# A change to a kernel

A Trainium2 kernel in Tile for eight cores. Each change is traced through the code before it is run; then its result is given, and at the end why.

## The inputs

From the reference program:

~~~python
D_MODEL = 1024
BATCH = 1
SEQ = 1024
DEPTH = 1
GRID_W = 64
CTX_LEN = 256
N_MIXERS = 2
M_HEADS = 4
M_DV = D_MODEL // M_HEADS
M_DK = M_DV // 2
M_CHUNK = 128
M_PROJ = 2 * M_HEADS * M_DK + 2 * M_HEADS * M_DV + 4 * M_HEADS
F_GROUPS = 8
F_GROUP_DIM = D_MODEL // F_GROUPS
FFN_DIM = 2816
CONV_W = 3
EPS = 1e-6
kernel_name = "hybrid_mlstm_fourier_dit_block"
_drawn_inputs = setup_float32
def setup_float32(seed: int = 0) -> dict:
    key = jax.random.key(0)
    ks = jax.random.split(key, 24)
    D, F = D_MODEL, FFN_DIM
    NA = (DEPTH + N_MIXERS - 1) // N_MIXERS
    NB = DEPTH // N_MIXERS
    nrm = jax.random.normal
    x = nrm(ks[0], (BATCH, SEQ, D), jnp.float32)
    c = nrm(ks[1], (BATCH, D), jnp.float32)
    ctx = nrm(ks[2], (BATCH, CTX_LEN, D), jnp.float32)
    c_ctx = nrm(ks[3], (D,), jnp.float32)
    ada_w = nrm(ks[4], (DEPTH, D, 6 * D), jnp.float32) * D ** -0.5
    ada_b = 0.02 * nrm(ks[5], (DEPTH, 6 * D), jnp.float32)
    pre_mix_g = 1.0 + 0.05 * nrm(ks[6], (DEPTH, D), jnp.float32)
    post_mix_g = 1.0 + 0.05 * nrm(ks[7], (DEPTH, D), jnp.float32)
    pre_ffn_g = 1.0 + 0.05 * nrm(ks[8], (DEPTH, D), jnp.float32)
    post_ffn_g = 1.0 + 0.05 * nrm(ks[9], (DEPTH, D), jnp.float32)
    ffn_up_w = nrm(ks[10], (DEPTH, D, 2 * F), jnp.float32) * D ** -0.5
    ffn_conv_w = nrm(ks[11], (DEPTH, CONV_W, F), jnp.float32) * CONV_W ** -0.5
    ffn_conv_b = 0.02 * nrm(ks[12], (DEPTH, F), jnp.float32)
    ffn_down_w = nrm(ks[13], (DEPTH, F, D), jnp.float32) * F ** -0.5
    m_in_w = nrm(ks[14], (NA, D, M_PROJ), jnp.float32) * D ** -0.5
    lin_b = 0.02 * nrm(ks[15], (NA, M_PROJ - 4 * M_HEADS), jnp.float32)
    f_base = jnp.linspace(3.0, 6.0, M_HEADS, dtype=jnp.float32)
    gn = 0.1 * nrm(ks[16], (NA, 4, M_HEADS), jnp.float32)
    gate_b = gn + jnp.stack([jnp.zeros_like(f_base), f_base, jnp.zeros_like(f_base), f_base])[None]
    m_in_b = jnp.concatenate([lin_b, gate_b.reshape(NA, 4 * M_HEADS)], axis=-1)
    m_norm_g = 1.0 + 0.05 * nrm(ks[17], (NA, M_HEADS * M_DV), jnp.float32)
    m_out_w = nrm(ks[18], (NA, M_HEADS * M_DV, D), jnp.float32) * (M_HEADS * M_DV) ** -0.5
    f_out_w = nrm(ks[19], (NB, D, D), jnp.float32) * D ** -0.5
    f_out_b = 0.02 * nrm(ks[20], (NB, D), jnp.float32)
    return {"x": x, "c": c, "ctx": ctx, "c_ctx": c_ctx,
            "ada_w": ada_w, "ada_b": ada_b,
            "pre_mix_g": pre_mix_g, "post_mix_g": post_mix_g,
            "pre_ffn_g": pre_ffn_g, "post_ffn_g": post_ffn_g,
            "ffn_up_w": ffn_up_w, "ffn_conv_w": ffn_conv_w, "ffn_conv_b": ffn_conv_b,
            "ffn_down_w": ffn_down_w,
            "m_in_w": m_in_w, "m_in_b": m_in_b, "m_norm_g": m_norm_g, "m_out_w": m_out_w,
            "f_out_w": f_out_w, "f_out_b": f_out_b}
def setup_float32(seed=0):
    import zlib
    import numpy as np
    out = dict(_drawn_inputs(seed))
    spreads = {}
    factors = {'ffn_conv_b': 7.751}
    for name, (base, spread) in spreads.items():
        noise = np.random.default_rng([zlib.crc32(name.encode()), seed]).standard_normal(out[name].shape)
        drawn = base * np.exp(spread * noise) if base else spread * noise
        out[name] = __import__('jax').numpy.asarray(drawn.astype(out[name].dtype))
    for name, factor in factors.items():
        out[name] = (out[name] * factor).astype(out[name].dtype)
    return out
def setup_inputs():
    return {k: jnp.asarray(v).astype(jnp.bfloat16) for k, v in setup_float32(0).items()}
~~~

## The kernel

This version passes the check below. Parts that the changes do not touch are left out, as marked.

~~~python
import concourse.bass as bass
from concourse import libnrt, mybir
AX = ("core_a", "core_b", "hbm")
BF = mybir.dt.bfloat16
F32 = mybir.dt.float32
ACT = mybir.ActivationFunctionType
ALU = mybir.AluOpType
AXX = mybir.AxisListType.X
EPS = 1e-6
NEG = -1e30
def input_shard_spec():
    return {
        "c": (None, AX),
        "c_ctx": (AX,),
        "ada_w": (None, AX, None),
    }
def kernel(tc, ins, outs):
    nc = tc.nc
    out = outs[0]
    V, S, G, T = nc.vector, nc.scalar, nc.gpsimd, nc.tensor
    ds = bass.ds
    pid = nc.partition_id()
    hd = pid // 2
    par = pid % 2
    partner = hd * 2 + par * (-1) + 1
    x, ctx = ins["x"], ins["ctx"]
    w_in, b_in = ins["m_in_w"], ins["m_in_b"]
    with tc.sbuf_pool(name="sb", bufs=1) as sb, tc.sbuf_pool(name="wk", bufs=4) as wk, tc.psum_pool(
        name="ps", bufs=6
    ) as psp, tc.psum_pool(name="pacc", bufs=1) as pacc:
        def ps(shape, dtype=F32):
            return psp.tile(shape, dtype, name="ps", tag="ps")
        def st(shape, dtype, name, tag=None):
            return sb.tile(shape, dtype, name=name, tag=tag or name)
        S.preload_act_table_set("natural_log_exp_and_others")
        sync_dep = mybir.DependencyInfo(mybir.DependencyClass.Sync, mybir.DependencyReason.DATA)
        def after(ins_, first):
            tc.add_manual_dep(ins_.ins, first.ins.name, sync_dep, reason="hold")
            return ins_
        c2 = st([128, 2], BF, "c2")
        G.dma_start(out=c2[:, 0:1], in_=ins["c"][0].unsqueeze(1))
        G.dma_start(out=c2[:, 1:2], in_=ins["c_ctx"][:].unsqueeze(1))
        adaw = st([128, 6144], BF, "adaw")
        nc.sync.dma_start(out=adaw[:, 0:2048], in_=ins["ada_w"][0, :, 0:2048])
        xx = [st([128, 2, 2, 1024], BF, f"xx{n}", tag=f"w{n}") for n in range(3)]
        xt = [xx[i // 2][:, 0, i % 2] for i in range(6)]
        xs = [xx[i // 2][:, 1, i % 2] for i in range(6)]
        for i in range(4):
            nc.sync.dma_start(
                out=xt[2 + i], in_=x[0, ds(128 * i + par * (512 + 128 * (3 - 2 * i)), 128), :]
            )
        for i in range(2):
            nc.sync.dma_start(out=xt[i], in_=ctx[0, ds(128 * i + par * (128 * (1 - 2 * i)), 128), :])
        vr = st([56, 128], BF, "vr")
        vr1 = st([28, 128], BF, "vr1")
        vr2 = st([88, 128], BF, "vr2")
        def rows(ap):
            return ap.rearrange("(a b) -> a b", b=128)
        S.dma_start(out=vr[0:48, :], in_=rows(ins["ada_b"][0]))
        S.dma_start(out=vr[48:56, :], in_=rows(ins["pre_mix_g"][0]))
        idf = st([128, 128], F32, "idf")
        G.memset(idf[:], 1.0)
        G.affine_select(out=idf[:], in_=idf[:], compare_op=ALU.is_equal, fill=0.0, base=0, pattern=[[-1, 128]], channel_multiplier=1)
        idb = st([128, 128], BF, "idb")
        G.tensor_copy(idb[:], idf[:])
        nidb = st([128, 128], BF, "nidb")
# ... lines 67 to 74 left out
        brow = st([1, 516], BF, "brow")
        b16 = st([1, 16], BF, "b16")
        G.dma_start(out=b16[:], in_=b_in[0:1, 3072:3088])
        G.dma_start(out=brow[:, 0:256], in_=b_in[0:1, ds(hd * 256 + 1024, 256)])
        G.dma_start(out=brow[:, 260:516], in_=b_in[0:1, ds(hd * 256 + 2048, 256)])
        G.dma_start(out=vr1[26:27, :], in_=b_in[0:1, ds(hd * 128, 128)])
        G.dma_start(out=vr1[27:28, :], in_=b_in[0:1, ds(hd * 128 + 512, 128)])
        for row, name in [(0, "pre_ffn_g"), (8, "post_mix_g"), (16, "post_ffn_g")]:
            G.dma_start(out=vr1[row : row + 8, :], in_=rows(ins[name][0]))
        G.dma_start(out=vr1[24:26, :], in_=rows(ins["m_norm_g"][0, ds(hd * 256, 256)]))
# ... lines 85 to 90 left out
        G.tensor_copy(tri[:], stk[:, ds(par, 2), :])
        G.tensor_scalar(out=msk[:], in0=tri[:], scalar1=-1.0, scalar2=-NEG, op0=ALU.add, op1=ALU.mult)
        def rsq(o, i, scale):
            G.tensor_scalar(out=o, in0=i, scalar1=scale, scalar2=EPS, op0=ALU.mult, op1=ALU.add)
            G.tensor_tensor(o, o, mhalf[:, 0 : o.shape[1]], op=ALU.pow)
        epsc = st([128, 1], F32, "epsc")
        V.memset(epsc[:], EPS)
        def rsa(o, i, scale):
            S.activation(o, i, ACT.Ln, scale=scale, bias=epsc[:])
            return S.activation(o, o, ACT.Exp, scale=-0.5)
        w3 = w_in[0].rearrange("(k p) n -> p k n", p=128)
        gw16 = st([128, 8, 16], BF, "gw16")
        wkk = st([128, 8, 128], BF, "wkk")
        wq = st([128, 8, 128], BF, "wq")
        wv = st([128, 8, 260], BF, "wv")
        wo = st([128, 8, 256], BF, "wo")
        wout = [st([128, 4, 1024], BF, f"wout{i}", tag=f"w{9 + i}") for i in range(2)]
        xr = st([128, 1024], BF, "xr")
        u3 = ins["ffn_up_w"][0].rearrange("(k p) n -> p k n", p=128)
        d3 = ins["ffn_down_w"][0].rearrange("(f p) n -> p f n", p=128)
# ... lines 111 to 114 left out
        slots = [f"w{i}" for i in (0, 1, 2, 3, 4, 5, 6, 7, 8, 9, 10, 0, 1, 2, 3, 4, 5)]
        fw = {}
        def load(n, gate=None):
            kind, q = pieces[n]
            t = st([128, 4096], BF, f"fw{n}", tag=slots[n])
            if kind == "u":
                v = t[:].rearrange("p (a k n) -> p a k n", a=2, k=8)
                d = [nc.sync.dma_start(out=v[:, a], in_=u3[:, :, a * 2816 + q * 256 : a * 2816 + q * 256 + 256]) for a in range(2)]
            else:
                v = t[:].rearrange("p (f n) -> p f n", n=1024)
                d = [
                    nc.sync.dma_start(out=v[:, 2 * h : 2 * h + 2], in_=d3[:, 4 * q + 2 * h : 4 * q + 2 * h + 2, :])
                    for h in range(2 if q < 5 else 1)
                ]
            if gate is not None:
                for i in d:
                    after(i, gate)
            fw[(kind, q)] = v
        adas = st([128, 96], F32, "adas")
        adr1 = st([128, 8, 32], F32, "adr1")
        adr2 = st([128, 8, 64], F32, "adr2")
        mx = st([128, 2], F32, "mx")
        mall = st([128, 8, 2], F32, "mall")
        stx = st([128, 258], BF, "stx")
        stall = st([128, 8, 258], BF, "stall")
        yT = st([128, 2, 512], BF, "yT")
        yall = st([128, 2, 8, 64], BF, "yall")
        fin = [st([128, 512], BF, f"fin{h}") for h in range(2)]
        fa = [st([128, 8, 512], BF, f"fa{h}") for h in range(2)]
        with tc.collective(
            replica_groups=[list(range(8))],
            shared_outs=[adr1[:], adr2[:], mall[:], stall[:], yall[:], fa[0][:], fa[1][:]],
            sems=7,
        ) as cc:
            sems = list(cc.sems)
            def bcast(o, i, **kw):
                s = sems.pop(0)
                inc = cc.remote_dma_broadcast_einops(o, i, remote_sem=s, **kw)
                cc.wait_inc(s, inc, acquire=[o])
# ... lines 154 to 160 left out
            for ct in range(16):
                T.matmul(pa[:, 2 * ct : 2 * ct + 2], lhsT=adaw[:, ct * 128 : (ct + 1) * 128], rhs=csil[:], start=True, stop=True)
            ad1 = V.tensor_copy(adas[:, 0:32], pa[:, 0:32])
            bcast(adr1[:], adas[:, 0:32], repeat="R p f -> S p R f")
            def held(**kw):
                after(nc.sync.dma_start(**kw), ad1)
            held(out=gw16[:], in_=w3[:, :, 3072:3088])
            held(out=wv[:, :, 0:256], in_=w3[:, :, ds(hd * 256 + 1024, 256)])
            held(out=wq[:], in_=w3[:, :, ds(hd * 128, 128)])
            held(out=wkk[:], in_=w3[:, :, ds(hd * 128 + 512, 128)])
            held(out=wo[:], in_=w3[:, :, ds(hd * 256 + 2048, 256)])
            held(out=adaw[:, 2048:6144], in_=ins["ada_w"][0, :, 2048:6144])
            held(out=vr2[0:66, :], in_=ins["ffn_conv_w"][0].rearrange("j (a b) -> (j a) b", b=128))
            held(out=vr2[66:88, :], in_=rows(ins["ffn_conv_b"][0]))
            wo3 = ins["m_out_w"][0].rearrange("(k p) n -> p k n", p=128)
            for i in range(2):
                held(out=wout[i][:], in_=wo3[:, 4 * i : 4 * i + 4, :])
            held(out=xr[0:64, :], in_=x[0, ds(pid * 64, 64), :])
            held(out=xr[64:128, :], in_=x[0, ds(hd * (-128) + par * 64 + 896, 64), :])
            for n in range(3):
                load(n, ad1)
            pv = ps([128, 84], BF)
            T.transpose(pv[:, 0:56], vr[:], idb[0:56, 0:56])
            vt = st([128, 84], F32, "vt")
            S.copy(vt[:, 0:56], pv[:, 0:56])
            b16v = b16[:].rearrange("p (g h) -> p g h", h=4)
            G.tensor_copy(brow[:, 256:258].unsqueeze(2), b16v[:, ds(par * 2, 2), ds(hd, 1)])
            G.tensor_copy(brow[:, 258:260].unsqueeze(2), b16v[:, ds(par * (-2) + 2, 2), ds(hd, 1)])
            pb = ps([128, 260])
            T.matmul(pb[:], lhsT=onesb[:], rhs=brow[:, 0:260], start=True, stop=True)
            bb = st([128, 260], F32, "bb")
            S.copy(bb[:], pb[:])
            def warm(n, rhs):
                p = ps([128, 512])
                for _ in range(n):
                    T.matmul(p[:, 0 : rhs.shape[1]], lhsT=idb[:], rhs=rhs, start=True, stop=True)
            warm(20, nidb[:])
            ss = st([128, 6], F32, "ss")
# ... lines 199 to 202 left out
            for n, i in enumerate(order):
                if n % 2 == 0:
                    S.activation(junk[:], xt[i], ACT.Square, accum_out=ss[:, i : i + 1])
                else:
# ... lines 207 to 209 left out
                    for q in (lo, lo + 1):
                        if lo == 0:
                            S.activation(xs[q], xt[q], ACT.Copy, scale=rs[:, q : q + 1])
                        else:
                            V.tensor_scalar_mul(xs[q], xt[q], rs[:, q : q + 1])
            ptx = [ps([128, 2, 512], BF) for _ in range(4)]
            for i in range(4):
                for k in range(8):
                    T.transpose(ptx[k // 2][:, k % 2, i * 128 : (i + 1) * 128], xs[2 + i][:, k * 128 : (k + 1) * 128], idb[:])
            ptc = [pacc.tile([128, 4, 256], BF, name="ptc", tag=f"acc{i}") for i in range(2)]
# ... lines 220 to 233 left out
            hxT = st([128, 8, 768], BF, "hxT")
            def affine(o, i, a, b, act):
                if act:
                    return S.activation(o, i, ACT.Identity, scale=a, bias=b)
                else:
                    return V.tensor_scalar(out=o, in0=i, scalar1=a, scalar2=b, op0=ALU.mult, op1=ALU.add)
# ... lines 240 to 249 left out
            vv = st([128, 6, 257], BF, "vv")
            V.memset(vv[:, :, 256:257], 1.0)
            def vmm(p, i, k):
                T.matmul(p[:], lhsT=hxT[:, k, i * 128 : (i + 1) * 128], rhs=wv[:, k, :], start=(k == 0), stop=(k == 7))
            def vevac(p, i):
                V.tensor_tensor(lz[:, :, i], p[:, 256:258], bb[:, 256:258], op=ALU.add)
                if i >= 2:
                    V.tensor_tensor(lz[:, :, 11 - i], p[:, 258:260], bb[:, 258:260], op=ALU.add)
                V.tensor_tensor(vv[:, i, 0:256], p[:, 0:256], bb[:, 0:256], op=ALU.add)
            p0, p1 = ps([128, 260]), ps([128, 260])
            for k in kk:
# ... lines 261 to 269 left out
            V.tensor_copy(vt[:, 56:84], pv1[:])
            V.tensor_scalar_mul(ng[:], vt[:, 80:82], 0.5)
            qT = st([128, 512], BF, "qT")
            kT = st([128, 768], BF, "kT")
            sg = st([128, 4, 256], F32, "sg")
            def oproj(j):
                p = ps([128, 256])
                T.matmul(p[:], lhsT=onesb[:], rhs=brow[:, 260:516], start=True, stop=False)
                for k in range(8):
                    T.matmul(p[:], lhsT=hxT[:, k, 256 + j * 128 : 384 + j * 128], rhs=wo[:, k, :], start=False, stop=(k == 7))
                return S.activation(sg[:, j, :], p[:], ACT.Tanh, scale=0.5)
# ... lines 281 to 284 left out
            with tc.issue_after(ln.ins):
                S.preload_act_table_set("exp_and_others")
            V.scalar_tensor_tensor(lf[:], in0=z, scalar=0.0, in1=lf[:], op0=ALU.min, op1=ALU.subtract)
            ex = st([128, 12], F32, "ex")
            V.memset(ex[:], 0.0)
# ... lines 290 to 309 left out
            oproj(0)
# ... lines 311 to 314 left out
            dm = st([128, 8], F32, "dm")
            def diag(d):
                pd = ps([128, 4, 128])
                for j in range(4):
                    col = 2 + j if d == 0 else 6 + j
                    T.matmul(pd[:, j, :], lhsT=ab[:, col : col + 1].to_broadcast([128, 128]), rhs=idb[:], start=True, stop=False)
                    T.matmul(pd[:, j, :], lhsT=idb[:], rhs=msk[:, 1 - d, :], start=False, stop=True)
                V.tensor_reduce(out=dm[:, 4 * d : 4 * d + 4], in_=pd[:], axis=AXX, op=ALU.max)
            diag(0)
            diag(1)
            pm = ps([128, 10])
            T.matmul(pm[:], lhsT=tm[:].to_broadcast([10, 128]), rhs=idf[0:10, 0:10], start=True, stop=True)
            pk = ps([128, 512])
            for k in range(8):
                T.matmul(pk[:], lhsT=wkk[:, k, :], rhs=hxT[:, k, 256:768], start=(k == 0), stop=(k == 7))
            S.activation(kT[:, 256:768], pk[:], ACT.Identity, bias=vt[:, 83:84])
# ... lines 331 to 334 left out
            oproj(1)
            tms = st([128, 10], F32, "tms")
            V.tensor_copy(tms[:], pm[:])
            rm = st([128, 12], F32, "rm")
            G.memset(rm[:, 0:1], 0.0)
            G.memset(rm[:, 7:8], NEG)
# ... lines 341 to 349 left out
            M = st([128, 8], F32, "M")
# ... lines 351 to 358 left out
            vt2 = st([128, 88], F32, "vt2")
            def ada_cols():
                V.tensor_reduce(out=mod[:, 16:48, :].rearrange("p a b -> p (a b)"), in_=adr2[:].rearrange("p r f -> p f r"), axis=AXX, op=ALU.add)
                V.tensor_tensor(mv[:], mod[:, 16:48, 0], vt[:, 16:48], op=ALU.add)
                V.scalar_tensor_tensor(A2[:], in0=mv[:, 16:24], scalar=1.0, in1=vt[:, 56:64], op0=ALU.add, op1=ALU.mult)
                V.tensor_tensor(pgc[:, 0, :], mv[:, 0:8], vt[:, 64:72], op=ALU.mult)
                V.tensor_tensor(pgc[:, 1, :], mv[:, 24:32], vt[:, 72:80], op=ALU.mult)
            def ada_rows():
                for a in range(2):
                    for hf in range(2):
                        p = ps([128, 4, 128])
                        for k in range(4):
                            kx = hf * 4 + k
                            T.matmul(p[:, k, :], lhsT=pgc[:, a, kx : kx + 1].to_broadcast([128, 128]), rhs=idb[:], start=True, stop=True)
                        S.copy(pgb[:, a, hf * 512 : (hf + 1) * 512], p[:].rearrange("p a b -> p (a b)"))
                p = ps([128, 88], BF)
                T.transpose(p[:], vr2[:], idb[0:88, 0:88])
                S.copy(vt2[:], p[:])
            Pall = st([128, 10, 512], BF, "Pall", tag="adaw")
            Pn = [Pall[:, i] for i in range(6)]
            Pf = [Pall[:, 6 + i] for i in range(4)]
            def brow_mm(p, j, col, d, masked):
                T.matmul(p[:, j * 128 : (j + 1) * 128], lhsT=Mb[:, col : col + 1].to_broadcast([128, 128]), rhs=nidb[:], start=True, stop=not masked)
                if masked:
                    T.matmul(p[:, j * 128 : (j + 1) * 128], lhsT=idb[:], rhs=msk[:, d, :], start=False, stop=True)
            def score(i):
                pS = ps([128, 512])
                T.matmul(pS[:], lhsT=kT[:, i * 128 : (i + 1) * 128], rhs=qT[:], start=True, stop=True)
                return pS
            def near(i, pS, p):
                lo = max(0, i - 2) * 128
                E = wk.tile([128, 512], F32, name="E", tag="E")
                S.activation(E[:, lo:], p[:, lo:], ACT.Exp, bias=a10[:, i : i + 1])
                V.tensor_tensor(Pn[i][:, lo:], pS[:, lo:], E[:, lo:], op=ALU.mult)
# ... lines 393 to 397 left out
            pkk = pacc.tile([128, 6, 128], BF, name="pkk", tag="acc0")
# ... lines 399 to 403 left out
            pa2 = ps([128, 64])
            for ct in range(32):
                T.matmul(pa2[:, 2 * ct : 2 * ct + 2], lhsT=adaw[:, (16 + ct) * 128 : (17 + ct) * 128], rhs=csil[:], start=True, stop=True)
            S.copy(adas[:, 32:96], pa2[:])
            bcast(adr2[:], adas[:, 32:96], repeat="R p f -> S p R f")
            pc = pacc.tile([128, 257], F32, name="pc", tag="acc1")
            for i in range(6):
                T.matmul(pc[:], lhsT=kw[:, i, :], rhs=vv[:, i, :], start=(i == 0), stop=(i == 5))
            sx = V.tensor_copy(stx[:, 0:257], pc[:])
            G.memset(stx[:, 257:258], 0.0)
            bcast(stall[:], stx[:], repeat="R p f -> S p R f")
            for n in range(3, 7):
                load(n, sx)
# ... lines 417 to 421 left out
            for o in range(4):
# ... lines 423 to 427 left out
                p = ps([128, 512])
# ... lines 429 to 431 left out
                E = wk.tile([128, 512], F32, name="E", tag="E")
                S.activation(E[:, :hi], p[:, :hi], ACT.Exp, bias=a10[:, 9 - o : 10 - o])
                V.tensor_tensor(Pf[o][:, :hi], pS[:, :hi], E[:, :hi], op=ALU.mult)
                if o == 2:
                    oproj(2)
# ... lines 437 to 442 left out
            E = wk.tile([128, 512], F32, name="E", tag="E")
# ... lines 444 to 446 left out
            th = oproj(3)
            sq = st([128, 4, 3], F32, "sq")
            V.memset(sq[:], 0.0)
            with tc.issue_after(th.ins):
                S.preload_act_table_set("natural_log_exp_and_others")
            t1 = st([128, 4, 256], F32, "t1", tag="hxT")
            hs = st([128, 4, 256], F32, "hs", tag="wv")
            hg = st([128, 4, 256], BF, "hg", tag="wo")
# ... lines 455 to 460 left out
            pns = []
            def absmax(r, f):
                V.scalar_tensor_tensor(r, in0=r, scalar=-1.0, in1=r, op0=ALU.mult, op1=ALU.max)
                V.tensor_tensor(r, r, f, op=ALU.max)
                V.reciprocal(r, r)
# ... lines 466 to 475 left out
            pfs = [pacc.tile([128, 257], F32, name="pf", tag=f"acc{i}") for i in range(2)] + [ps([128, 257]) for _ in range(2)]
# ... lines 477 to 486 left out
            for b in range(2):
# ... lines 488 to 491 left out
                rsa(hr[:, 2 * b : 2 * b + 2], hss[:, 2 * b : 2 * b + 2], 1.0 / 256)
            for n, j in enumerate(js):
                V.scalar_tensor_tensor(hg[:, n, :], in0=sg[:, j, :], scalar=1.0, in1=hs[:, n, :], op0=ALU.add, op1=ALU.mult)
            warm(6, hg[:, 0:2, :].rearrange("p a b -> p (a b)"))
# ... lines 496 to 506 left out
            with tc.issue_after(ya.ins):
                S.activation(junk[:], xr[:], ACT.Square, accum_out=sq[:, 3, 0:1])
            for n in range(7, 9):
                load(n, yi)
            ada_cols()
            ada_rows()
            warm(7, yT[:, 0, :])
# ... lines 514 to 516 left out
            for c, sl in enumerate(cuts):
# ... lines 518 to 526 left out
                S.activation(junk[:, sl], u[:, sl], ACT.Square, accum_out=sq[:, 1, c : c + 1])
                V.scalar_tensor_tensor(junk2[:, sl], in0=u[:, sl], scalar=2.0, in1=xr[:, sl], op0=ALU.mult, op1=ALU.mult, accum_out=sq[:, 2, c : c + 1])
            for n in range(9, 17):
                load(n)
            warm(13, yT[:, 1, :])
# ... lines 532 to 557 left out
            with tc.issue_after(af.ins):
                S.preload_act_table_set("silu_and_others")
            actT = st([128, 22, 128], BF, "actT")
            acc = [pacc.tile([128, 512], F32, name="acc", tag=f"acc{i}") for i in range(2)]
            def up(g):
                nf_ = 4 if g < 5 else 2
                pg_ = ps([128, 4, 2, 64])
                pu = ps([128, 4, 128])
                for f in range(nf_):
                    w = fw[("u", (4 * g + f) // 2)]
                    fs = slice((f % 2) * 128, (f % 2) * 128 + 128)
                    for a, o in ((1, pg_[:, f].rearrange("p r t -> p (r t)")), (0, pu[:, f])):
                        for k in range(8):
                            T.matmul(o, lhsT=w[:, a, k, fs], rhs=hx2T[:, k, :], start=(k == 0), stop=(k == 7))
                tg = wk.tile([128, 4, 2, 64], F32, name="tg", tag="E")
                for f in range(nf_):
                    ft = 4 * g + f
                    S.activation(tg[:, f], pg_[:, f], ACT.Identity, scale=vt2[:, 22 + ft : 23 + ft], bias=vt2[:, 66 + ft : 67 + ft])
                for f in range(nf_):
                    ft = 4 * g + f
                    V.scalar_tensor_tensor(tg[:, f, :, 1:64], in0=pg_[:, f, :, 0:63], scalar=vt2[:, ft : ft + 1], in1=tg[:, f, :, 1:64], op0=ALU.mult, op1=ALU.add)
                    V.scalar_tensor_tensor(tg[:, f, :, 0:63], in0=pg_[:, f, :, 1:64], scalar=vt2[:, 44 + ft : 45 + ft], in1=tg[:, f, :, 0:63], op0=ALU.mult, op1=ALU.add)
                sv = wk.tile([128, 4, 128], F32, name="sv", tag="E")
                S.activation(sv[:, 0:nf_], tg[:, 0:nf_].rearrange("p f r t -> p f (r t)"), ACT.Silu)
                V.tensor_tensor(actT[:, 4 * g : 4 * g + nf_, :], sv[:, 0:nf_], pu[:, 0:nf_], op=ALU.mult)
            def down(g):
                for f in range(4 if g < 5 else 2):
                    ft = 4 * g + f
                    for hf in range(2):
                        T.matmul(acc[hf][:], lhsT=actT[:, ft, :], rhs=fw[("d", g)][:, f, hf * 512 : (hf + 1) * 512], start=(ft == 0), stop=(ft == 21))
# ... lines 588 to 608 left out
            for arm in tc.SwitchCoreId([mybir.EngineType.Pool, mybir.EngineType.SP], n=128):
# ... lines 610 to 622 left out
                if rank == 0:
                    total = sum(bin(mask(phys(base + r), dst)).count("1") for r in range(8))
                    for hf in range(2):
                        sl = slice(hf * 512, (hf + 1) * 512)
                        cc.wait_inc(sems[hf], total, acquire=[fa[hf][:]])
                        nc.sync.dma_start(out=out[0, 0:512, sl].rearrange("(r t) n -> t r n", t=64), in_=fa[hf][0:64])
                        for i in range(4):
# ... lines 630 to 632 left out
~~~

## The check

Each version is built for the chip and then run in the instruction-level simulator with its race detector on. The run must end, and the outputs must be finite and agree with the reference within bounds. A version can fail by a data race, a semaphore race, a deadlock, NaN or inf, wrong values, a read of memory that it has not written, or a refusal by the build. The simulator fills memory that was never written with NaN and refuses most reads of bytes that still belong to an earlier tile. Tile gives a tile its slot at its first write; tiles of one tag take their slots in the order in which the code first writes them, while other ready work may be reordered; a deadlock over slots is found when the kernel is built.

## Change 1, to the kernel above

~~~diff
--- before.py
+++ after.py
@@ -17,7 +17,18 @@
 def kernel(tc, ins, outs):
     nc = tc.nc
     out = outs[0]
-    V, S, G, T = nc.vector, nc.scalar, nc.gpsimd, nc.tensor
+    class Ordered:
+        def __init__(self, engine):
+            self.engine = engine
+        def __getattr__(self, name):
+            call = getattr(self.engine, name)
+            def run(*args, **kw):
+                done = call(*args, **kw)
+                if hasattr(done, "ins"):
+                    tc.keep_in_program_order(done)
+                return done
+            return run
+    V, S, G, T, Y = (Ordered(e) for e in (nc.vector, nc.scalar, nc.gpsimd, nc.tensor, nc.sync))
     ds = bass.ds
     pid = nc.partition_id()
     hd = pid // 2
@@ -41,16 +52,16 @@
         G.dma_start(out=c2[:, 0:1], in_=ins["c"][0].unsqueeze(1))
         G.dma_start(out=c2[:, 1:2], in_=ins["c_ctx"][:].unsqueeze(1))
         adaw = st([128, 6144], BF, "adaw")
-        nc.sync.dma_start(out=adaw[:, 0:2048], in_=ins["ada_w"][0, :, 0:2048])
+        Y.dma_start(out=adaw[:, 0:2048], in_=ins["ada_w"][0, :, 0:2048])
         xx = [st([128, 2, 2, 1024], BF, f"xx{n}", tag=f"w{n}") for n in range(3)]
         xt = [xx[i // 2][:, 0, i % 2] for i in range(6)]
         xs = [xx[i // 2][:, 1, i % 2] for i in range(6)]
         for i in range(4):
-            nc.sync.dma_start(
+            Y.dma_start(
                 out=xt[2 + i], in_=x[0, ds(128 * i + par * (512 + 128 * (3 - 2 * i)), 128), :]
             )
         for i in range(2):
-            nc.sync.dma_start(out=xt[i], in_=ctx[0, ds(128 * i + par * (128 * (1 - 2 * i)), 128), :])
+            Y.dma_start(out=xt[i], in_=ctx[0, ds(128 * i + par * (128 * (1 - 2 * i)), 128), :])
         vr = st([56, 128], BF, "vr")
         vr1 = st([28, 128], BF, "vr1")
         vr2 = st([88, 128], BF, "vr2")
@@ -58,6 +69,16 @@
             return ap.rearrange("(a b) -> a b", b=128)
         S.dma_start(out=vr[0:48, :], in_=rows(ins["ada_b"][0]))
         S.dma_start(out=vr[48:56, :], in_=rows(ins["pre_mix_g"][0]))
+        brow = st([1, 516], BF, "brow")
+        b16 = st([1, 16], BF, "b16")
+        Y.dma_start(out=b16[:], in_=b_in[0:1, 3072:3088])
+        Y.dma_start(out=brow[:, 0:256], in_=b_in[0:1, ds(hd * 256 + 1024, 256)])
+        Y.dma_start(out=brow[:, 260:516], in_=b_in[0:1, ds(hd * 256 + 2048, 256)])
+        Y.dma_start(out=vr1[26:27, :], in_=b_in[0:1, ds(hd * 128, 128)])
+        Y.dma_start(out=vr1[27:28, :], in_=b_in[0:1, ds(hd * 128 + 512, 128)])
+        for row, name in [(0, "pre_ffn_g"), (8, "post_mix_g"), (16, "post_ffn_g")]:
+            Y.dma_start(out=vr1[row : row + 8, :], in_=rows(ins[name][0]))
+        Y.dma_start(out=vr1[24:26, :], in_=rows(ins["m_norm_g"][0, ds(hd * 256, 256)]))
         idf = st([128, 128], F32, "idf")
         G.memset(idf[:], 1.0)
         G.affine_select(out=idf[:], in_=idf[:], compare_op=ALU.is_equal, fill=0.0, base=0, pattern=[[-1, 128]], channel_multiplier=1)
@@ -72,16 +93,6 @@
         G.memset(mhalf[:], -0.5)
         stk = st([128, 3, 128], F32, "stk")
         V.memset(stk[:], 1.0)
-        brow = st([1, 516], BF, "brow")
-        b16 = st([1, 16], BF, "b16")
-        G.dma_start(out=b16[:], in_=b_in[0:1, 3072:3088])
-        G.dma_start(out=brow[:, 0:256], in_=b_in[0:1, ds(hd * 256 + 1024, 256)])
-        G.dma_start(out=brow[:, 260:516], in_=b_in[0:1, ds(hd * 256 + 2048, 256)])
-        G.dma_start(out=vr1[26:27, :], in_=b_in[0:1, ds(hd * 128, 128)])
-        G.dma_start(out=vr1[27:28, :], in_=b_in[0:1, ds(hd * 128 + 512, 128)])
-        for row, name in [(0, "pre_ffn_g"), (8, "post_mix_g"), (16, "post_ffn_g")]:
-            G.dma_start(out=vr1[row : row + 8, :], in_=rows(ins[name][0]))
-        G.dma_start(out=vr1[24:26, :], in_=rows(ins["m_norm_g"][0, ds(hd * 256, 256)]))
         for a in range(3):
             sgn = 1 if a != 1 else -1
             G.affine_select(out=stk[:, a, :], in_=stk[:, a, :], compare_op=ALU.is_ge, fill=0.0, base=0, pattern=[[sgn, 128]], channel_multiplier=-sgn)
@@ -90,6 +101,15 @@
         G.tensor_scalar_mul(nidb[:], idf[:], -1.0)
         G.tensor_copy(tri[:], stk[:, ds(par, 2), :])
         G.tensor_scalar(out=msk[:], in0=tri[:], scalar1=-1.0, scalar2=-NEG, op0=ALU.add, op1=ALU.mult)
+        vv = st([128, 6, 257], BF, "vv")
+        V.memset(vv[:, :, 256:257], 1.0)
+        ex = st([128, 12], F32, "ex")
+        V.memset(ex[:], 0.0)
+        rm = st([128, 12], F32, "rm")
+        V.memset(rm[:, 0:1], 0.0)
+        V.memset(rm[:, 7:8], NEG)
+        sq = st([128, 4, 3], F32, "sq")
+        V.memset(sq[:], 0.0)
         def rsq(o, i, scale):
             G.tensor_scalar(out=o, in0=i, scalar1=scale, scalar2=EPS, op0=ALU.mult, op1=ALU.add)
             G.tensor_tensor(o, o, mhalf[:, 0 : o.shape[1]], op=ALU.pow)
@@ -119,11 +139,11 @@
             t = st([128, 4096], BF, f"fw{n}", tag=slots[n])
             if kind == "u":
                 v = t[:].rearrange("p (a k n) -> p a k n", a=2, k=8)
-                d = [nc.sync.dma_start(out=v[:, a], in_=u3[:, :, a * 2816 + q * 256 : a * 2816 + q * 256 + 256]) for a in range(2)]
+                d = [Y.dma_start(out=v[:, a], in_=u3[:, :, a * 2816 + q * 256 : a * 2816 + q * 256 + 256]) for a in range(2)]
             else:
                 v = t[:].rearrange("p (f n) -> p f n", n=1024)
                 d = [
-                    nc.sync.dma_start(out=v[:, 2 * h : 2 * h + 2], in_=d3[:, 4 * q + 2 * h : 4 * q + 2 * h + 2, :])
+                    Y.dma_start(out=v[:, 2 * h : 2 * h + 2], in_=d3[:, 4 * q + 2 * h : 4 * q + 2 * h + 2, :])
                     for h in range(2 if q < 5 else 1)
                 ]
             if gate is not None:
@@ -139,6 +159,7 @@
         stall = st([128, 8, 258], BF, "stall")
         yT = st([128, 2, 512], BF, "yT")
         yall = st([128, 2, 8, 64], BF, "yall")
+        V.memset(stx[:, 257:258], 0.0)
         fin = [st([128, 512], BF, f"fin{h}") for h in range(2)]
         fa = [st([128, 8, 512], BF, f"fa{h}") for h in range(2)]
         with tc.collective(
@@ -160,41 +181,39 @@
             pa = ps([128, 32])
             for ct in range(16):
                 T.matmul(pa[:, 2 * ct : 2 * ct + 2], lhsT=adaw[:, ct * 128 : (ct + 1) * 128], rhs=csil[:], start=True, stop=True)
+            b16v = b16[:].rearrange("p (g h) -> p g h", h=4)
+            G.tensor_copy(brow[:, 256:258].unsqueeze(2), b16v[:, ds(par * 2, 2), ds(hd, 1)])
+            G.tensor_copy(brow[:, 258:260].unsqueeze(2), b16v[:, ds(par * (-2) + 2, 2), ds(hd, 1)])
             ad1 = V.tensor_copy(adas[:, 0:32], pa[:, 0:32])
             bcast(adr1[:], adas[:, 0:32], repeat="R p f -> S p R f")
             def held(**kw):
-                after(nc.sync.dma_start(**kw), ad1)
+                after(Y.dma_start(**kw), ad1)
             held(out=gw16[:], in_=w3[:, :, 3072:3088])
             held(out=wv[:, :, 0:256], in_=w3[:, :, ds(hd * 256 + 1024, 256)])
             held(out=wq[:], in_=w3[:, :, ds(hd * 128, 128)])
             held(out=wkk[:], in_=w3[:, :, ds(hd * 128 + 512, 128)])
             held(out=wo[:], in_=w3[:, :, ds(hd * 256 + 2048, 256)])
-            held(out=adaw[:, 2048:6144], in_=ins["ada_w"][0, :, 2048:6144])
             held(out=vr2[0:66, :], in_=ins["ffn_conv_w"][0].rearrange("j (a b) -> (j a) b", b=128))
             held(out=vr2[66:88, :], in_=rows(ins["ffn_conv_b"][0]))
             wo3 = ins["m_out_w"][0].rearrange("(k p) n -> p k n", p=128)
             for i in range(2):
                 held(out=wout[i][:], in_=wo3[:, 4 * i : 4 * i + 4, :])
+            held(out=adaw[:, 2048:6144], in_=ins["ada_w"][0, :, 2048:6144])
             held(out=xr[0:64, :], in_=x[0, ds(pid * 64, 64), :])
             held(out=xr[64:128, :], in_=x[0, ds(hd * (-128) + par * 64 + 896, 64), :])
             for n in range(3):
                 load(n, ad1)
-            pv = ps([128, 84], BF)
-            T.transpose(pv[:, 0:56], vr[:], idb[0:56, 0:56])
+            pv = pacc.tile([128, 56], BF, name="pv", tag="acc0")
+            T.transpose(pv[:], vr[:], idb[0:56, 0:56])
             vt = st([128, 84], F32, "vt")
-            S.copy(vt[:, 0:56], pv[:, 0:56])
-            b16v = b16[:].rearrange("p (g h) -> p g h", h=4)
-            G.tensor_copy(brow[:, 256:258].unsqueeze(2), b16v[:, ds(par * 2, 2), ds(hd, 1)])
-            G.tensor_copy(brow[:, 258:260].unsqueeze(2), b16v[:, ds(par * (-2) + 2, 2), ds(hd, 1)])
-            pb = ps([128, 260])
+            pb = pacc.tile([128, 260], F32, name="pb", tag="acc1")
             T.matmul(pb[:], lhsT=onesb[:], rhs=brow[:, 0:260], start=True, stop=True)
             bb = st([128, 260], F32, "bb")
-            S.copy(bb[:], pb[:])
             def warm(n, rhs):
                 p = ps([128, 512])
                 for _ in range(n):
                     T.matmul(p[:, 0 : rhs.shape[1]], lhsT=idb[:], rhs=rhs, start=True, stop=True)
-            warm(20, nidb[:])
+            warm(24, nidb[:])
             ss = st([128, 6], F32, "ss")
             rs = st([128, 6], F32, "rs")
             junk = st([128, 1024], BF, "junk")
@@ -212,6 +231,8 @@
                             S.activation(xs[q], xt[q], ACT.Copy, scale=rs[:, q : q + 1])
                         else:
                             V.tensor_scalar_mul(xs[q], xt[q], rs[:, q : q + 1])
+            S.copy(vt[:, 0:56], pv[:])
+            S.copy(bb[:], pb[:])
             ptx = [ps([128, 2, 512], BF) for _ in range(4)]
             for i in range(4):
                 for k in range(8):
@@ -247,8 +268,6 @@
                 affine(hxT[:, k, 0:256], ptc[k // 4][:, k % 4, :], A1[:, k, 1:2], B1[:, k, 1:2], k // 4)
             lz = st([128, 2, 10], F32, "lz")
             li, z = lz[:, 0], lz[:, 1]
-            vv = st([128, 6, 257], BF, "vv")
-            V.memset(vv[:, :, 256:257], 1.0)
             def vmm(p, i, k):
                 T.matmul(p[:], lhsT=hxT[:, k, i * 128 : (i + 1) * 128], rhs=wv[:, k, :], start=(k == 0), stop=(k == 7))
             def vevac(p, i):
@@ -282,11 +301,8 @@
             V.scalar_tensor_tensor(lf[:], in0=z, scalar=-1.0, in1=z, op0=ALU.mult, op1=ALU.max)
             S.activation(lf[:], lf[:], ACT.Exp, scale=-1.0)
             ln = S.activation(lf[:], lf[:], ACT.Ln, bias=1.0)
-            with tc.issue_after(ln.ins):
-                S.preload_act_table_set("exp_and_others")
+            S.preload_act_table_set("exp_and_others")
             V.scalar_tensor_tensor(lf[:], in0=z, scalar=0.0, in1=lf[:], op0=ALU.min, op1=ALU.subtract)
-            ex = st([128, 12], F32, "ex")
-            V.memset(ex[:], 0.0)
             V.tensor_tensor_scan(ex[:, 1:7], onesf[:, 0:6], lf[:, 0:6], 0.0, ALU.mult, ALU.add)
             V.tensor_tensor_scan(ex[:, 8:12], onesf[:, 0:4], lf[:, 6:10], 0.0, ALU.mult, ALU.add)
             pq = ps([128, 512])
@@ -307,7 +323,10 @@
             V.tensor_copy(ab[:], a10[:])
             abf = st([128, 10], F32, "abf")
             V.tensor_copy(abf[:], ab[:])
-            oproj(0)
+            pk = ps([128, 512])
+            for k in range(8):
+                T.matmul(pk[:], lhsT=wkk[:, k, :], rhs=hxT[:, k, 256:768], start=(k == 0), stop=(k == 7))
+            S.activation(kT[:, 256:768], pk[:], ACT.Identity, bias=vt[:, 83:84])
             pt = ps([10, 128])
             T.transpose(pt[:], abf[:], idf[:])
             tm = st([10, 1], F32, "tm")
@@ -322,22 +341,16 @@
                 V.tensor_reduce(out=dm[:, 4 * d : 4 * d + 4], in_=pd[:], axis=AXX, op=ALU.max)
             diag(0)
             diag(1)
-            pm = ps([128, 10])
-            T.matmul(pm[:], lhsT=tm[:].to_broadcast([10, 128]), rhs=idf[0:10, 0:10], start=True, stop=True)
-            pk = ps([128, 512])
-            for k in range(8):
-                T.matmul(pk[:], lhsT=wkk[:, k, :], rhs=hxT[:, k, 256:768], start=(k == 0), stop=(k == 7))
-            S.activation(kT[:, 256:768], pk[:], ACT.Identity, bias=vt[:, 83:84])
             pkc = ps([128, 256])
             for k in range(8):
                 T.matmul(pkc[:], lhsT=wkk[:, k, :], rhs=hxT[:, k, 0:256], start=(k == 0), stop=(k == 7))
             S.activation(kT[:, 0:256], pkc[:], ACT.Identity, bias=vt[:, 83:84])
-            oproj(1)
+            pm = ps([128, 10])
+            T.matmul(pm[:], lhsT=tm[:].to_broadcast([10, 128]), rhs=idf[0:10, 0:10], start=True, stop=True)
+            oproj(3)
+            oproj(2)
             tms = st([128, 10], F32, "tms")
             V.tensor_copy(tms[:], pm[:])
-            rm = st([128, 12], F32, "rm")
-            G.memset(rm[:, 0:1], 0.0)
-            G.memset(rm[:, 7:8], NEG)
             V.tensor_tensor_scan(rm[:, 1:7], tms[:, 0:6], tms[:, 0:6], 0.0, ALU.max, ALU.max)
             V.tensor_tensor_scan(rm[:, 8:12], tms[:, 6:10], tms[:, 6:10], NEG, ALU.max, ALU.max)
             V.tensor_tensor(mx[:, 0:1], Gs[:, 10:11], rm[:, 6:7], op=ALU.add)
@@ -363,17 +376,13 @@
                 V.scalar_tensor_tensor(A2[:], in0=mv[:, 16:24], scalar=1.0, in1=vt[:, 56:64], op0=ALU.add, op1=ALU.mult)
                 V.tensor_tensor(pgc[:, 0, :], mv[:, 0:8], vt[:, 64:72], op=ALU.mult)
                 V.tensor_tensor(pgc[:, 1, :], mv[:, 24:32], vt[:, 72:80], op=ALU.mult)
-            def ada_rows():
-                for a in range(2):
-                    for hf in range(2):
-                        p = ps([128, 4, 128])
-                        for k in range(4):
-                            kx = hf * 4 + k
-                            T.matmul(p[:, k, :], lhsT=pgc[:, a, kx : kx + 1].to_broadcast([128, 128]), rhs=idb[:], start=True, stop=True)
-                        S.copy(pgb[:, a, hf * 512 : (hf + 1) * 512], p[:].rearrange("p a b -> p (a b)"))
-                p = ps([128, 88], BF)
-                T.transpose(p[:], vr2[:], idb[0:88, 0:88])
-                S.copy(vt2[:], p[:])
+            def ada_rows(a):
+                for hf in range(2):
+                    p = ps([128, 4, 128])
+                    for k in range(4):
+                        kx = hf * 4 + k
+                        T.matmul(p[:, k, :], lhsT=pgc[:, a, kx : kx + 1].to_broadcast([128, 128]), rhs=idb[:], start=True, stop=True)
+                    S.copy(pgb[:, a, hf * 512 : (hf + 1) * 512], p[:].rearrange("p a b -> p (a b)"))
             Pall = st([128, 10, 512], BF, "Pall", tag="adaw")
             Pn = [Pall[:, i] for i in range(6)]
             Pf = [Pall[:, 6 + i] for i in range(4)]
@@ -401,19 +410,14 @@
             kw = st([128, 6, 128], BF, "kw")
             for i in range(6):
                 V.tensor_scalar_mul(kw[:, i, :], pkk[:, i, :], ws[:, i : i + 1])
-            pa2 = ps([128, 64])
-            for ct in range(32):
-                T.matmul(pa2[:, 2 * ct : 2 * ct + 2], lhsT=adaw[:, (16 + ct) * 128 : (17 + ct) * 128], rhs=csil[:], start=True, stop=True)
-            S.copy(adas[:, 32:96], pa2[:])
-            bcast(adr2[:], adas[:, 32:96], repeat="R p f -> S p R f")
-            pc = pacc.tile([128, 257], F32, name="pc", tag="acc1")
-            for i in range(6):
-                T.matmul(pc[:], lhsT=kw[:, i, :], rhs=vv[:, i, :], start=(i == 0), stop=(i == 5))
-            sx = V.tensor_copy(stx[:, 0:257], pc[:])
-            G.memset(stx[:, 257:258], 0.0)
-            bcast(stall[:], stx[:], repeat="R p f -> S p R f")
-            for n in range(3, 7):
-                load(n, sx)
+            def state():
+                pc = pacc.tile([128, 257], F32, name="pc", tag="acc1")
+                for i in range(6):
+                    T.matmul(pc[:], lhsT=kw[:, i, :], rhs=vv[:, i, :], start=(i == 0), stop=(i == 5))
+                sx = V.tensor_copy(stx[:, 0:257], pc[:])
+                bcast(stall[:], stx[:], repeat="R p f -> S p R f")
+                for n in range(3, 7):
+                    load(n, sx)
             min_ = st([128, 2], F32, "min_")
             G.tensor_copy(min_[:], mall[:, ds(partner, 1), :].squeeze(1))
             G.tensor_scalar(out=Mb[:, 4:8], in0=M[:, 4:8], scalar1=min_[:, 0:1], scalar2=None, op0=ALU.max)
@@ -425,6 +429,8 @@
                 for j in range(o, 4):
                     brow_mm(p, j, j, 0, j == o)
                 near(2 + o, pS, p)
+                if o == 0:
+                    state()
                 p = ps([128, 512])
                 for j in range(o + 1):
                     brow_mm(p, j, 7 - j, 1, j == o)
@@ -432,8 +438,6 @@
                 E = wk.tile([128, 512], F32, name="E", tag="E")
                 S.activation(E[:, :hi], p[:, :hi], ACT.Exp, bias=a10[:, 9 - o : 10 - o])
                 V.tensor_tensor(Pf[o][:, :hi], pS[:, :hi], E[:, :hi], op=ALU.mult)
-                if o == 2:
-                    oproj(2)
                 if o == 1:
                     V.tensor_tensor(mt[:], Gs[:, 2:10], Mb[:], op=ALU.add)
                     S.activation(fl[:], mt[:], ACT.Exp, scale=-1.0)
@@ -444,11 +448,6 @@
             S.activation(E[:], p[:], ACT.Exp, bias=min_[:, 0:1])
             qb = st([128, 512], BF, "qb")
             V.tensor_tensor(qb[:], qT[:], E[:], op=ALU.mult)
-            th = oproj(3)
-            sq = st([128, 4, 3], F32, "sq")
-            V.memset(sq[:], 0.0)
-            with tc.issue_after(th.ins):
-                S.preload_act_table_set("natural_log_exp_and_others")
             t1 = st([128, 4, 256], F32, "t1", tag="hxT")
             hs = st([128, 4, 256], F32, "hs", tag="wv")
             hg = st([128, 4, 256], BF, "hg", tag="wo")
@@ -489,10 +488,17 @@
                     j = js[n]
                     V.scalar_tensor_tensor(hs[:, n, :], in0=pfs[n][:, 0:256], scalar=rn[:, 4 + n : 5 + n], in1=t1[:, j, :], op0=ALU.mult, op1=ALU.add)
                     S.activation(hj[:], hs[:, n, :], ACT.Square, accum_out=hss[:, n : n + 1])
-                rsa(hr[:, 2 * b : 2 * b + 2], hss[:, 2 * b : 2 * b + 2], 1.0 / 256)
+                rsq(hr[:, 2 * b : 2 * b + 2], hss[:, 2 * b : 2 * b + 2], 1.0 / 256)
+                if b == 0:
+                    oproj(1)
+                    oproj(0)
             for n, j in enumerate(js):
                 V.scalar_tensor_tensor(hg[:, n, :], in0=sg[:, j, :], scalar=1.0, in1=hs[:, n, :], op0=ALU.add, op1=ALU.mult)
-            warm(6, hg[:, 0:2, :].rearrange("p a b -> p (a b)"))
+            pa2 = ps([128, 64])
+            for ct in range(32):
+                T.matmul(pa2[:, 2 * ct : 2 * ct + 2], lhsT=adaw[:, (16 + ct) * 128 : (17 + ct) * 128], rhs=csil[:], start=True, stop=True)
+            S.copy(adas[:, 32:96], pa2[:])
+            bcast(adr2[:], adas[:, 32:96], repeat="R p f -> S p R f")
             py = [ps([128, 512], BF) for _ in range(2)]
             for n, j in enumerate(js):
                 if n % 2:
@@ -504,13 +510,13 @@
             yi = V.tensor_scalar_mul(yT[:, 0, :], py[0][:], ng[:, 0:1])
             ya = S.activation(yT[:, 1, :], py[1][:], ACT.Copy, scale=ng[:, 1:2])
             bcast(yall[:], yT[:], rearrange="R p c (S t) -> S p c R t")
-            with tc.issue_after(ya.ins):
-                S.activation(junk[:], xr[:], ACT.Square, accum_out=sq[:, 3, 0:1])
+            S.activation(junk[:], xr[:], ACT.Square, accum_out=sq[:, 3, 0:1])
+            S.preload_act_table_set("natural_log_exp_and_others")
             for n in range(7, 9):
                 load(n, yi)
+            warm(8, yT[:, 0, :])
             ada_cols()
-            ada_rows()
-            warm(7, yT[:, 0, :])
+            ada_rows(0)
             u = st([128, 1024], F32, "u", tag="hxT")
             x1 = st([128, 1024], F32, "x1", tag="sg")
             cuts = (slice(0, 512), slice(512, 896), slice(896, 1024))
@@ -524,11 +530,24 @@
                         n += 1
                 S.activation(junk[:, sl], p[:], ACT.Square, accum_out=sq[:, 0, c : c + 1])
                 V.tensor_tensor(u[:, sl], p[:], pgb[:, 0, sl], op=ALU.mult)
-                S.activation(junk[:, sl], u[:, sl], ACT.Square, accum_out=sq[:, 1, c : c + 1])
                 V.scalar_tensor_tensor(junk2[:, sl], in0=u[:, sl], scalar=2.0, in1=xr[:, sl], op0=ALU.mult, op1=ALU.mult, accum_out=sq[:, 2, c : c + 1])
+                if c == 0:
+                    S.activation(junk[:, sl], u[:, sl], ACT.Square, accum_out=sq[:, 1, c : c + 1])
+            S.activation(junk[:, cuts[1]], u[:, cuts[1]], ACT.Square, accum_out=sq[:, 1, 1:2])
+            V.scalar_tensor_tensor(junk2[:, cuts[2]], in0=u[:, cuts[2]], scalar=1.0, in1=u[:, cuts[2]], op0=ALU.mult, op1=ALU.mult, accum_out=sq[:, 1, 2:3])
             for n in range(9, 17):
                 load(n)
-            warm(13, yT[:, 1, :])
+            warm(6, yT[:, 1, :])
+            pg2 = []
+            for hf in range(2):
+                p = ps([128, 4, 128])
+                for k in range(4):
+                    kx = hf * 4 + k
+                    T.matmul(p[:, k, :], lhsT=pgc[:, 1, kx : kx + 1].to_broadcast([128, 128]), rhs=idb[:], start=True, stop=True)
+                pg2.append(p)
+            pvt = ps([128, 88], BF)
+            T.transpose(pvt[:], vr2[:], idb[0:88, 0:88])
+            warm(8, yT[:, 1, :])
             sm = st([128, 4], F32, "sm")
             V.tensor_reduce(out=sm[:], in_=sq[:], axis=AXX, op=ALU.add)
             r1 = st([128, 1], F32, "r1")
@@ -555,8 +574,10 @@
                 for k in range(4):
                     kx = 4 * hf + k
                     af = affine(hx2T[:, kx, :], ph[:, k, :], A2[:, kx : kx + 1], mv[:, 8 + kx : 9 + kx], hf)
-            with tc.issue_after(af.ins):
-                S.preload_act_table_set("silu_and_others")
+            S.preload_act_table_set("silu_and_others")
+            for hf in range(2):
+                S.copy(pgb[:, 1, hf * 512 : (hf + 1) * 512], pg2[hf][:].rearrange("p a b -> p (a b)"))
+            S.copy(vt2[:], pvt[:])
             actT = st([128, 22, 128], BF, "actT")
             acc = [pacc.tile([128, 512], F32, name="acc", tag=f"acc{i}") for i in range(2)]
             def up(g):
~~~

### Trace

1. The hunks in order.
- `Ordered` wraps V, S, G, T and a new Y (sync); every returned instruction goes through `tc.keep_in_program_order`.
- The first loads move from `nc.sync` to Y (`adaw`, `xt`).
- `brow`, `b16` and `vr1` loads move from G to Y, earlier.
- `vv`, `ex`, `rm`, `sq` and `stx[:, 257:258]` memsets move early, those of `rm` and `stx[:, 257:258]` from G onto V.
- `load` and `held` use Y; the hold on `adaw[:, 2048:6144]` goes after `wout`.
- `brow` gate columns are copied earlier; `pv` and `pb` leave tag `ps` for `acc0` and `acc1`; their copies go behind the `xs` loop; `warm` becomes 24.
- Two `issue_after` wrappers around table preloads become plain calls, and the wrapped preload after `oproj(3)` moves behind the `xr` Square.
- `pk` moves before `pt`; `oproj` is called 3, 2 early and 1, 0 inside the `b` loop.
- `pa2` and the `adr2` broadcast move from before the `o` loop to after `hg`; `pc`/`stall` become `state()`, called at `o == 0`.
- `rsa` becomes `rsq` for `hr`.
- `ada_rows` is split; `pg2` and `pvt` stay in `ps` until after the silu preload; some Square work moves from S to V.

2. The early loads. `brow[:, 0:256]`, `brow[:, 260:516]` and `b16` are written by Y before the G copies into `brow[:, 256:260]` and before `T.matmul(pb[:], ..., rhs=brow[:, 0:260]...)`. All 260 columns have a writer. The Trainium skill's DMA page puts plain copies on SP, so the queue change is legal. This closes.

3. The moved memsets. `ex[:, 0]` and `ex[:, 7]` get 0.0 before the scans write `ex[:, 1:7]` and `ex[:, 8:12]`; `rm[:, 0:1]` likewise, and `rm[:, 7:8]` gets NEG. `stx[:, 257:258]` is zeroed before `state()` broadcasts `stx`. Closed by those lines.

4. `pv` and `pb` in `acc0` and `acc1`. Does `ptc`, with tags `acc0` and `acc1`, collide? `S.copy(vt[:, 0:56], pv[:])` and `S.copy(bb[:], pb[:])` are written before the `ptc` line, and read only `pv` and `pb`; in S's order they come behind the `xs` loop's S instructions, which do not need `ptc` either. They release both slots without needing `ptc`. In bytes, `pb` is 260 × 4 = 1040, inside one 2 KiB bank. Closed.

5. Semaphores. `sems=7`; `bcast` pops one each for `adr1`, (left-out `mall`), `stall`, `adr2`, `yall`, with two left for `sems[hf]`. The count of calls is unchanged; `stall` and `adr2` merely swap their semaphores, the same way on every core. Closed.

6. `pa2` and the slot of `adaw`. The reads are now:
`T.matmul(pa2[:, 2 * ct : 2 * ct + 2], lhsT=adaw[:, (16 + ct) * 128 : (17 + ct) * 128], ...)`, written after the `hg` loop. But
`Pall = st([128, 10, 512], BF, "Pall", tag="adaw")` shares that tag in pool `sb`, whose `bufs=1`. There is one slot, and `Pall` takes it at its first write. Who writes `Pall` first? `near` does: `V.tensor_tensor(Pn[i][:, lo:], pS[:, lo:], E[:, lo:], op=ALU.mult)`, at the latest in the `o` loop at `near(2 + o, pS, p)` for o = 0, that is `Pn[2]`.
Can `adaw` be released before that? Its release depends on all its accessors, and its last accessors are the 32 `pa2` matmuls, ct = 0, 15, 31, reading columns 2048 to 6143. So the first `Pall` write waits on `pa2`.

7. Can T bring `pa2` forward past the loop? T is now `Ordered`, so each T instruction is passed to `tc.keep_in_program_order`. `pa2` must follow every T instruction written before it: the `o` loop's scores, the `pfs` work, `oproj(1)` and `oproj(0)`. So the question is whether these can all issue while no `Pall` write has happened.

8. The `o` loop by hand with V stuck at its first `Pall` write. Take the most favourable case, with no earlier `near` call.
- o = 0: a score fills a `pS` slot; masks fill a `p` slot; S writes E number 1 from `p`, freeing `p`. V cannot run `Pn[2]`, so `pS` and E 1 stay. V is in order too, so `sx` in `state()`, which follows `near`, does not run. The far part makes E 2, whose reader `Pf[0]` is also stuck.
- o = 1: the same with E 3 and E 4. Tag E in `wk` has `bufs=4`, and none of the four has been read.
- o = 2: E 5 has no slot, so S stops at that Exp and the `p` tile stays held.
- PSUM tag `ps` has 6 slots: three `pS` are held by then, plus two mask tiles whose Exp cannot run. o = 3 adds a `pS` and then needs a mask tile: a seventh slot. T stops inside the loop.
So `pa2` is not reached, `adaw` is not released, and `Pall` gets no slot. That is a cycle: `Pall` write → release of `adaw` → `pa2` → T's order → `ps` slot → V's `Pall` write.

9. Does any left-out line break the cycle? Lines 423 to 427 of the original assign `pS` in the loop and could place it differently, but E's four slots and `Pn`/`Pf` are in printed lines. A second, independent closure does not count slots: the moved `pa2` follows `V.scalar_tensor_tensor(hs[:, n, :], in0=pfs[n][:, 0:256]...)` and `hg` in the text, and T's attention products before it must consume `Pall` for the result; those T instructions cannot issue without its writes. Their exact lines are left out, but step 8 does not need them.
The original avoided this because `pa2` stood before the loop and T's ready work could be reordered.

10. The same pattern at `hxT`. `t1 = st(..., "t1", tag="hxT")` is read by the `hs` line as `in1=t1[:, j, :]`, so it is written before `oproj(1)` and `oproj(0)`, which read `hxT[:, k, 256 + j * 128 : 384 + j * 128]`. The write of `t1` waits for these matmuls. They need `ps` slots, behind two `pfs` tiles in `ps` and the `pns` tiles, whose allocation is left out. This is a likely second cycle, met later.
`hg` with tag `wo` is written after `oproj(0)`, so that one closes.

11. The rest. `rsq` works on G with SBUF operands `hr`, `hss` and `mhalf`, within GpSimd's reach. In the tail, `pg2` and `pvt` hold three of six `ps` slots until the copies after the affines; `ada_rows(0)` is already evacuated by then. No need to go further.

12. Ranking. The first obstacle is the single `adaw` slot: `Pall` is written before the last reads of `adaw`, and T's fixed order forbids hoisting them. It does not depend on timing and is found when slots are handed out at build. The `hxT` pattern is second. No data race or wrong value is reached, because the wait precedes any reuse. The forecast is a deadlock over slots.

Verdict before the run: it deadlocks (chance of passing: 4 in 100).

### Result

The version deadlocked.

~~~text
concourse.bass_interp.DeadlockException: Deadlock detected!
Tile Pall_591 (needed by I-601, InstTensorTensor from kernel.py::26) is waiting for a slot of tag 'adaw' of pool 'sb' (bufs=1); all of that tag's slots are held by adaw_117.
If the tiles on a line above must be live at the same time, raise bufs= for their tag or give some of them another tag.
Core 0, ins I-606, InstTensorTensor from kernel.py::26 deadlocked waiting for instruction I-601, InstTensorTensor from kernel.py::26 to start in instruction I-606
Core 0, ins I-615, InstTensorScalarPtr from kernel.py::26 deadlocked waiting for instruction I-606, InstTensorTensor from kernel.py::26 to start in instruction I-615
Core 0, ins I-619, InstTensorScalarPtr from kernels/tile_own_
~~~

## Trying a fix

Step 6 found it: Pall_591 is the tile I-601 writes, adaw_117 the holder of bufs=1; I-606, I-615 queue behind. The 32 `pa2` reads must precede `Pall`; their copy follows them, the broadcast stays. Step 10's `t1` needs `oproj(1)`, `oproj(0)` earlier likewise.

~~~diff
--- before.py
+++ after.py
@@ -384,4 +384,8 @@
                         T.matmul(p[:, k, :], lhsT=pgc[:, a, kx : kx + 1].to_broadcast([128, 128]), rhs=idb[:], start=True, stop=True)
                     S.copy(pgb[:, a, hf * 512 : (hf + 1) * 512], p[:].rearrange("p a b -> p (a b)"))
+            pa2 = ps([128, 64])
+            for ct in range(32):
+                T.matmul(pa2[:, 2 * ct : 2 * ct + 2], lhsT=adaw[:, (16 + ct) * 128 : (17 + ct) * 128], rhs=csil[:], start=True, stop=True)
+            S.copy(adas[:, 32:96], pa2[:])
             Pall = st([128, 10, 512], BF, "Pall", tag="adaw")
             Pn = [Pall[:, i] for i in range(6)]
@@ -449,4 +453,6 @@
             qb = st([128, 512], BF, "qb")
             V.tensor_tensor(qb[:], qT[:], E[:], op=ALU.mult)
+            oproj(1)
+            oproj(0)
             t1 = st([128, 4, 256], F32, "t1", tag="hxT")
             hs = st([128, 4, 256], F32, "hs", tag="wv")
@@ -490,13 +496,6 @@
                     S.activation(hj[:], hs[:, n, :], ACT.Square, accum_out=hss[:, n : n + 1])
                 rsq(hr[:, 2 * b : 2 * b + 2], hss[:, 2 * b : 2 * b + 2], 1.0 / 256)
-                if b == 0:
-                    oproj(1)
-                    oproj(0)
             for n, j in enumerate(js):
                 V.scalar_tensor_tensor(hg[:, n, :], in0=sg[:, j, :], scalar=1.0, in1=hs[:, n, :], op0=ALU.add, op1=ALU.mult)
-            pa2 = ps([128, 64])
-            for ct in range(32):
-                T.matmul(pa2[:, 2 * ct : 2 * ct + 2], lhsT=adaw[:, (16 + ct) * 128 : (17 + ct) * 128], rhs=csil[:], start=True, stop=True)
-            S.copy(adas[:, 32:96], pa2[:])
             bcast(adr2[:], adas[:, 32:96], repeat="R p f -> S p R f")
             py = [ps([128, 512], BF) for _ in range(2)]
~~~

All reads of `adaw` and `hxT` now precede the tiles that reuse their slots, in T's own order. `pa2` takes one `ps` slot, emptied by S without V; the two `oproj` tiles are emptied the same way. No SBUF is added, and the order of broadcasts and semaphores stays. The risk left is a third cycle in the fixed order of the left-out attention or tail lines, which the first stop hid. Chance of passing: 77 in 100.

The patched version passed the check.

The run confirms that the patched version passes, on the simulator and not on a chip. It cures the `adaw` cycle, giving up the late place of the `pa2` matmuls and of `oproj(1)`, `oproj(0)`. "The 32 `pa2` reads must precede `Pall`" is too strong: a free slot for `Pall` would do. "Step 10's `t1` needs" states as fact what rests on left-out `pns` lines; no run tested that hunk alone.

## Why change 1 failed

The rule, from the code and the message: a tile takes its slot at its first write, and the slot is freed only after every accessor of its holder. In the passing kernel `pa2` stood before the `o` loop and T's order was not pinned, so `pa2`, which reads no `Pall` data, could run ahead of the first `Pall` write and let the slot go.

On a chip. The build stops while the instructions are being ordered, so no program exists and nothing reaches a chip.

The trace in hindsight. Steps 6 and 7 decided it: the `adaw` slot, the moved `pa2`, T's fixed order.

Step 8 is false in "E 5 has no slot, so S stops at that Exp": in the case that step takes, with no earlier `near` call, S stops earlier, at o == 1, because `S.activation(fl[:], mt[:], ACT.Exp, scale=-1.0)` needs `mt`, which stuck V has not made. The cycle stands.

Step 8 assumed no earlier `near` call, and lines 393 to 397 are left out. The message puts I-606, a second TensorTensor, directly behind I-601, where step 8's case would have the `sx` copy, and a TensorScalarPtr behind that; this likely shows two calls before the `kw` muls. The `kw` muls then wait behind the stuck write, and T stops at the `pc` matmuls in `state()` at o == 0, before any count of slots matters. Step 9's attention products and step 10's `pns` rested on left-out lines. Step 10's `hxT` cycle was never seen: the patched version keeps that tag sharing but puts both late `oproj` calls before `t1`, so the run does not show whether the cycle was real.

To carry over. When reads of a tile are moved later and the engine's program order is pinned, check every tile that shares its single-slot tag: if the successor's first write now comes before the moved reads, and those reads wait on it, the slot never frees.
